# A change to a kernel

A Trainium2 kernel in raw Bass. Each change is traced through the code before it is run; then its result is given, and at the end why.

## The inputs

From the reference program:

~~~python
D_MODEL = 1024
BATCH = 1
SEQ = 256
DEPTH = 2
HEAD_DIM = 64
ATTN_Q_HEADS = 8
ATTN_KV_HEADS = 2
ATTN_GROUP = ATTN_Q_HEADS // ATTN_KV_HEADS
ATTN_WIDTH = ATTN_Q_HEADS * HEAD_DIM
ATTN_KV_WIDTH = ATTN_KV_HEADS * HEAD_DIM
WINDOW = 128
ATTN_BLOCK = 128
RWKV_HEADS = 8
RWKV_WIDTH = RWKV_HEADS * HEAD_DIM
DECAY_LORA = 64
ICLR_LORA = 64
GATE_LORA = 128
RWKV_SIZES = (RWKV_WIDTH, RWKV_WIDTH, RWKV_WIDTH, DECAY_LORA, ICLR_LORA, GATE_LORA)
RWKV_COLS = sum(RWKV_SIZES)
RWKV_LN_EPS = 64e-5
RET_HEADS = 8
RET_WIDTH = RET_HEADS * HEAD_DIM
RET_CHUNK = 128
ROPE_BASE = 10000.0
N_BRANCH = 3
IN_SIZES = (ATTN_WIDTH, ATTN_KV_WIDTH, ATTN_KV_WIDTH, RWKV_COLS,
            RET_WIDTH, RET_WIDTH, RET_WIDTH, RET_WIDTH, N_BRANCH * D_MODEL)
IN_WIDTH = sum(IN_SIZES)
D_FF = -((-8 * D_MODEL) // (3 * 256)) * 256
NORM_EPS = 1e-6
DEPTH_2 = 1
MIX_WIDTH = D_MODEL
MLSTM_WIDTH = MIX_WIDTH // 2
MLSTM_HEADS = 4
MLSTM_HEAD_DIM = MLSTM_WIDTH // MLSTM_HEADS
MLSTM_CHUNK = 128
def setup_inputs(seed=0):
    out = dict(first_inputs(seed))
    for name, value in second_inputs(seed + 1).items():
        if name != "x":
            out[name + "_2"] = value
    return out
def setup_inputs(seed=0):
    import zlib
    import numpy as np
    out = dict(_drawn_inputs(seed))
    spreads = {}
    factors = {'attn_q_norm_g': 8.0,
     'attn_k_norm_g': 8.0,
     'attn_sinks': 29.424,
     'rwkv_w2': 8.0,
     'rwkv_k_k': 7.343,
     'rwkv_k_a': 4.51,
     'rwkv_lnx_g': 4.644,
     'rwkv_lnx_b': 4.991,
     'b_ada_2': 2.696,
     'g_mix_2': 5.49,
     'conv_qk_b_2': 34.292,
     'mlstm_norm_g_2': 8.0,
     'conv_hy_b_2': 3.012,
     'hy_freq_2': 5.851,
     'hyena_norm_g_2': 8.0,
     'g_ffn_2': 5.645,
     'g_final_2': 8.007}
    for name, (base, spread) in spreads.items():
        noise = np.random.default_rng([zlib.crc32(name.encode()), seed]).standard_normal(out[name].shape)
        drawn = base * np.exp(spread * noise) if base else spread * noise
        out[name] = jnp.asarray(drawn.astype(out[name].dtype))
    for name, factor in factors.items():
        out[name] = (out[name] * factor).astype(out[name].dtype)
    return out
~~~

## The kernel

This version passes the check below. Parts that the changes do not touch are left out, as marked.

~~~python
import math
from contextlib import ExitStack
import numpy as np
import concourse.bass as bass
import concourse.mybir as mybir
from concourse.alu_op_type import AluOpType as ALU
F32 = mybir.dt.float32
U32 = mybir.dt.uint32
F32R = mybir.dt.float32r
ACT = mybir.ActivationFunctionType
AX = mybir.AxisListType.X
P = 128
T = 256
TT = T // P
# ... lines 15 to 18 left out
HEADS = 8
HB = HEADS * HD // P
F_FF = 2816
FB = F_FF // P
W_IN = 7680
EPS = 1e-6
# ... lines 25 to 30 stand in the diff
    0, 1, 2, 6, 10, 14, 15, 16, 20, 24, 28, 32, 36)
RW_BLOCKS = 14
H2, DH2 = 4, 128
EXPERTS, CAP, F_E = 16, 32, 2048
IN2 = 3600
RING, SLOT = 3, 4096
# ... lines 37 to 67 left out
BLOCK = 1 << BASE_LEVEL
# ... lines 69 to 75 left out
    before = sum(2 if m in TILED else 1 for m in SPLIT if m < n)
# ... lines 77 to 79 left out
C_ID, C_ONES, C_BD, C_PERM, C_DUP, C_COS, C_SIN = 0, 128, 256, 384, 512, 768, 1024
C_LVL = 1280
C_GRAM = C_LVL + (LEVELS - BASE_LEVEL) * P
C_CAUSAL = C_GRAM + 512
C_BAND = C_CAUSAL + P
# ... lines 85 to 90 left out
D_CS, D_CI, D_MASK, D_Z, D_SEL, D_IOTA, D_TOK, D_NT = 0, 1024, 2048, 3072, 3328, 3840, 4096, 4098
# ... lines 92 to 100 left out
def layer_constants():
# ... lines 102 to 117 left out
        at = C_LVL + (n - BASE_LEVEL) * P
        c[:, at:at + P] = (p // (2 * m) == f // (2 * m)) & (p // m % 2 == 0) & (f // m % 2 == 1)
    for n, keep in enumerate([p > f, p <= f, p < f, p <= f]):
# ... lines 121 to 166 left out
def pack_second(a):
    rows = lambda v: np.concatenate([v, np.zeros((P - v.shape[0],) + v.shape[1:], v.dtype)], axis=0)
    b = a["b_in_2"][0]
    bias = np.concatenate([b[:2048], b[2064:]])
# ... lines 171 to 176 left out
def build(nc, io):
    ctx = ExitStack()
    with ctx:
# ... lines 180 to 196 left out
        small = sb("small", [P, 64])
        tri = sb("tri", [P, 2 * TT * HEADS * P])
        solve_tmp = sb("solve_tmp", [P, 144])
# ... lines 200 to 203 left out
        bias = sb("bias", [P, 4])
        PS = ctx.enter_context(nc.psum_tensor("PS", [P, 8, 512], F32))
        def w_(at, *dims):
            n = 1
            for d in dims:
                n *= d
            v = work[:, at:at + n]
            if len(dims) == 2:
                v = v.rearrange("p (a b) -> p a b", b=dims[1])
            if len(dims) == 3:
                v = v.rearrange("p (a b c) -> p a b c", b=dims[1], c=dims[2])
            if len(dims) == 4:
                v = v.rearrange("p (a b c d) -> p a b c d", b=dims[1], c=dims[2], d=dims[3])
            return v
# ... lines 218 to 229 left out
        ident, ones, bd = con[:, C_ID:C_ID + P], con[:, C_ONES:C_ONES + P], con[:, C_BD:C_BD + P]
        perm = con[:, C_PERM:C_PERM + P]
        epsc, lnxc, onec = bias[:, 0:1], bias[:, 1:2], bias[:, 2:3]
        X1, X2, X3 = (w_(n * 1024, HB, T) for n in range(3))
        W1S = w_(2048, HEADS, P)
        LM, Q1 = (tri[:, n * TT * HEADS * P:(n + 1) * TT * HEADS * P].rearrange("p (u s) -> p u s", s=P) for n in range(2))
        Q0 = w_(0, TT * HEADS, P)
        LP = proj[:, B_K:B_K + 4, :].rearrange("p a b -> p (a b)").rearrange("p (c i) -> p c i", i=BLOCK)
        XB = proj[:, B_LORA:B_LORA + 2, :].rearrange("p a b -> p (a b)").rearrange("p (i c) -> p i c", c=BLOCK // 2)
        KK, AT = w_(3072, HB, T), w_(4096, HB, T)
        AR = w_(5120, HB, TT, 2, P)
        GT, Y = w_(7168, HB, T), w_(8192, HB, T)
        GM = w_(9216, HEADS, 3 * P)
        SHIFT = w_(0, RW_BLOCKS, T)
        VTOK, BKT = w_(13312, TT, 512), w_(14336, 2, 512)
        RHS, U, ST = w_(2048, HEADS, HD), w_(2560, HEADS, HD), w_(15872, HB, 2, HD)
        MID, SC, MIDE = small[:, 0:8].rearrange("p (a b) -> p a b", b=TT), small[:, 8:12], small[:, 12:16]
        MX, MM, SK, SUM = small[:, 16:24], small[:, 24:32], small[:, 32:40], small[:, 40:48]
        ATS, SCO, PT = w_(0, 5, T), w_(9216, 1024), w_(10240, HEADS, P)
        KDUP, VATT = w_(1280, 2, T), w_(1792, TT, P)
        DEC, SM = tri[:, 0:HEADS * 3 * P].rearrange("p (h s) -> p h s", s=3 * P), w_(3072, HEADS, 3 * P)
        ROT = w_(12288, HB, T)
        GATED = w_(6144, HB, T)
        VRET, XR = w_(14336, TT, 512), w_(14336, HB, T)
        SQ, STD, RSTD = w_(5120, KD, T), w_(0, T), w_(256, T)
# ... lines 255 to 286 left out
        mod_rows = w_(15360, 512)
# ... lines 288 to 309 left out
        layer_sems = range(z_ready.num, oc_ready.num + 1)
        assert sorted(s.num for s in L.values()) == list(layer_sems)
# ... lines 312 to 322 left out
        def hrow(h):
            return slice(HD * (h % 2), HD * (h % 2) + HD)
        def matrix(t, h):
            return HEADS * t + HEADS // 2 * (h % 2) + h // 2
        c2 = w_(12288, D_WORK)
        c3 = cond.rearrange("p k n -> p (k n)")[:, 0:D_N - D_WORK]
        p2 = w_(16384, P2_N)
# ... lines 330 to 333 left out
        MASK2 = c2[:, D_MASK:D_MASK + 1024]
        FILT, KF = w_(0, TT, 4, 512), w_(4096, TT, 2, 2, 512)
        HYW3, DELTA = w_(8192, 2048), w_(10240, 2048)
        YF = w_(10240, TT, 2, 512)
        TMP = w_(8192, 4, 512)
        WIN = proj[:, 56:60, :].rearrange("p a b -> p (a b)").rearrange("p (a b) -> p a b", b=512)
        ZTOK = WIN
# ... lines 341 to 353 stand in the diff
        XS = proj[:, 8:24, :].rearrange("p e (k s) -> p e k s", s=CAP)
        XSE = proj[:, 24, :].rearrange("p (k s) -> p k s", s=CAP)
        PICK = rounded("pick", "proj", 25 * T, [TT, 512])
        GE = proj[:, 29, :]
        flat = lambda a: proj[:, a:a + 2, :].rearrange("p a b -> p (a b)")
        HSE, HE, HTE, YE = flat(32), flat(34), flat(36), flat(38)
# ... lines 360 to 368 left out
        E2F = w_(0, 4, T)
        G_STAT = stat[:, 0:4 * TT]
        more_slots = w_(0, 4, SLOT)
# ... lines 372 to 381 left out
            return tri[:, 0:SLOT] if at == RING else more_slots[:, at - RING - 1, :]
        def place_full(m):
            return place_sems[PLACES[turn(m) % RING_E]]
        def expert_full(pair, m):
            return PLACE_BASE[PLACES[turn(m) % RING_E]] + 16 * (PAIR * EXPERT_SLOTS // RING_E * pair + turn(m) // RING_E + 1)
        def first_slot(m):
# ... lines 388 to 394 stand in the diff
            moe_sum vec2 out_done place6 place7 h2_scaled z_conv ye_last""".split()
        again = list(L.values())
# ... lines 397 to 403 stand in the diff
         moe_sum, vec2, out_done, place6, place7, h2_scaled, z_conv, ye_last) = (S[n] for n in names2)
        BASE2 = START + LAYERS * LAYER_BLOCKS
        FULL2 = 32 * LAYERS * LAYER_SLOTS // RING
        place_sems = ring_full + [place6, place7]
        PLACE_BASE = [FULL2 + 32 * 5, FULL2 + 32 * 3, FULL2 + 32 * 4] + [0] * (RING_E - RING)
        def out_place(n):
# ... lines 410 to 414 left out
        def second_sync(sp, load, by_rows):
# ... lines 416 to 480 left out
            for n, last in enumerate(OUT_ENDS):
                k = slice(OUT_ENDS[n - 1] + 1 if n else 0, last + 1)
# ... lines 483 to 487 left out
        def second_tensor(pe):
            nt = nc.tensor
            def token_sums(bank, x, lo=0, hi=2, last=2):
                for t in range(TT):
                    for k in range(lo, hi):
                        mm = nt.matmul(PS[:, bank + t, 0:1], x[:, k, P * t:P * (t + 1)], ones[:, 0:1], start=(k == 0), stop=(k == last - 1))
                return mm
            def token_rows(bank):
                for t in range(TT):
                    mm = nt.transpose(PS[:, bank, T + P * t:T + P * (t + 1)], N_STAT[:, t:t + 1].broadcast_to([P, P]), ident)
                mm.then_inc(ss2, 1)
            def four_columns(bank, src, signal):
                for b in range(4):
                    for t in range(TT):
                        c = TT * b + t
                        mm = nt.matmul(PS[:, bank, c:c + 1], src[:, b, P * t:P * (t + 1)], ones[:, 0:1], start=True, stop=True)
                mm.then_inc(signal, 1)
            def four_rows(bank, n):
                pe.wait_ge(r_rs, n)
                for b in range(4):
                    for t in range(TT):
                        c, at = TT * b + t, T * (b % 2) + P * t
                        mm = nt.transpose(PS[:, bank + b // 2, at:at + P], G_STAT[:, c:c + 1].broadcast_to([P, P]), ident)
                mm.then_inc(r_wide, 1)
            def product(q, weight, moving, kn, n_blocks=2, m=P, scaled=None):
                if q >= 2:
                    if q - 2 < 16:
                        pe.wait_ge(act2, q - 1)
# ... lines 516 to 563 left out
            def mlstm():
                pe.wait_ge(act2, 8)
                pe.wait_ge(kf_out, 6)
                for t in range(TT):
                    for b in range(H2):
                        mm = nt.transpose(PS[:, 4 + t, P * b:P * (b + 1)], proj[:, 8 + b, P * t:P * (t + 1)], ident)
                mm.then_inc(m_tr, 1)
# ... lines 571 to 604 stand in the diff
                n = q - 16
                for k in range(lo, hi):
                    at = 2048 * (n % 2) + 256 * k + P * b
                    mm = nt.matmul(PS[:, OUT_BANK[n], T * b:T * (b + 1)], ring[:, out_place(n), at:at + P], hT[:, k, :],
                                   start=(k == 0), stop=(k == KD - 1))
# ... lines 610 to 625 stand in the diff
                            mm = nt.matmul(PS[:, 2 + 2 * kt + s, :], CS[:, t, s, P * kt:P * (kt + 1)], ZTOK[:, t, :], start=(t == 0), stop=(t == 1))
                        return mm
                    for kt in range(TT):
                        if kt == 1:
                            pe.wait_ge(cat_ready if o else m_h, 1 if o else H2)
                        spectrum(kt, 0)
# ... lines 632 to 652 left out
                for k in range(KD):
                    nt.matmul(PS[:, 5, 0:EXPERTS], mod[:, 24 + k:25 + k].broadcast_to([P, P]), wrt[:, k, :], start=(k == 0), stop=(k == KD - 1))
                for odd in range(2):
                    for half in range(2):
                        c = EXPERTS + 4 * odd
                        nt.matmul(PS[64 * half:64 * half + 64, 5, c:c + 4], ident[:, odd::2], mod[:, 24 + half:32:2], start=True, stop=True)
                pe.wait_ge(r_sq, 2)
                four_columns(2, E2F, r_ss)
            def out():
# ... lines 662 to 664 left out
                pe.wait_ge(act2, 16)
# ... lines 666 to 683 left out
            def route():
# ... lines 685 to 691 left out
                def turned_tokens(lo, hi):
                    for i in range(lo, hi):
                        t, g = i // 2, i % 2
                        for b in range(4):
                            mm = nt.transpose(PS[:, 4 + i, P * b:P * (b + 1)], TOKENS[:, 4 * g + b, P * t:P * (t + 1)], ident)
# ... lines 697 to 699 left out
                for t in range(TT):
                    mm = nt.transpose(PS[0:EXPERTS, 3, P * t:P * (t + 1)], LOG[:, t, :], ident)
# ... lines 702 to 707 left out
                nt.matmul(PS[:, 3, :], ones[0:EXPERTS, :], DIAG[0:EXPERTS, :], start=True, stop=True).then_inc(row_ready, 1)
                pe.wait_ge(topk_done, 2)
                for a in range(2):
                    mm = nt.matmul(PS[:, 2, EXPERTS * a:EXPERTS * (a + 1)], REP[:, a, :, :].rearrange("p a b -> p (a b)"),
                                   ident[0:EXPERTS, 0:EXPERTS], start=True, stop=True)
# ... lines 713 to 733 left out
            def turned(e):
                pe.wait_ge(he_ready, e + 1)
                for c in range(4):
                    mm = nt.transpose(PS[:, 4, P * c:P * (c + 1)], HE[:, c::4], ident)
# ... lines 738 to 760 left out
            def scatter(lo, hi):
                for b in range(lo, hi):
                    src = (YE, YE2)[b // 4]
# ... lines 764 to 837 left out
        def second_scalar(act):
            na = nc.scalar
            def root(n):
                act.wait_ge(ss2, (1, 3, 4)[n - 1])
                at = (2, 6, 2)[n - 1]
                na.activation(N_STAT, PS[:, at:at + TT, 0], ACT.Sqrt, bias=epsc, scale=1.0 / D).then_inc(std2, 1)
            def shifted():
                for k in range(KD):
                    act.wait_ge(h2_scaled, k + 1)
                    na.activation(hT[:, k, :], hT[:, k, :], ACT.Identity, bias=mod[:, k:k + 1]).then_inc(h2_ready, 1)
            def four_roots(n):
                act.wait_ge(r_ss, n)
                na.activation(G_STAT, PS[:, 2, 0:4 * TT], ACT.Sqrt, bias=epsc, scale=1.0 / P).then_inc(r_std, 1)
# ... lines 851 to 853 left out
            def proj_out(lo, hi):
                for q in range(lo, hi):
                    act.wait_ge(block_done, BASE2 + q + 1)
                    at = IN2_BLOCKS[q // 2]
                    for b in range(2):
                        if at is None:
                            n = 2 * (q % 2) + b
                            ins = na.activation(G4[0:H2, n, :], PS[0:H2, q % 2, T * b:T * (b + 1)], ACT.Identity,
                                                bias=p2[0:H2, P2_BG + n:P2_BG + n + 1])
                        else:
                            n = at + 2 * (q % 2) + b
                            ins = na.activation(proj[:, n, :], PS[:, q % 2, T * b:T * (b + 1)], ACT.Sigmoid if at == 12 else ACT.Identity,
                                                bias=p2[:, P2_BIN + n:P2_BIN + n + 1])
                    ins.then_inc(act2, 1)
            def filter_windows(lo, hi):
                for i in range(lo, hi):
# ... lines 870 to 872 left out
                    na.activation(WIN[:, i % 2, :], DELTA[:, 512 * c:512 * (c + 1)], ACT.Exp, scale=c3[:, D_NT - D_WORK + t:D_NT - D_WORK + t + 1]).then_inc(f_win, 1)
            def filter_spectra(lo, hi):
                for i in range(lo, hi):
                    o, s, kt = i // 4, i // 2 % 2, i % 2
                    act.wait_ge(kf_ready, i + 1)
                    na.activation(KF[:, kt, o, s, :], PS[:, 4 + i % 4, :], ACT.Copy).then_inc(kf_out, 1)
# ... lines 879 to 892 left out
            na.activation(LF[0:H2], LF[0:H2], ACT.Exp, scale=-1.0).then_inc(ln_rows, 1)
            act.wait_ge(ln_rows, 1)
            na.activation(LF[0:H2], LF[0:H2], ACT.Ln, bias=onec[0:H2, :]).then_inc(ln_rows, 1)
# ... lines 896 to 898 left out
            proj_out(7, 8)
            filter_spectra(4, 8)
            act.wait_ge(m_tr, 1)
            for t in range(TT):
                na.activation(VT2[:, t, :], PS[:, 4 + t, :], ACT.Copy).then_inc(m_out, 1)
            act.wait_ge(rows_ready, 2)
# ... lines 905 to 916 stand in the diff
                    act.wait_ge(z_tr, 2 * o + t + 1)
                    na.activation(ZTOK[:, t, :], PS[:, 6 + t if o else (7, 0)[t], :], ACT.Copy).then_inc(z_out, 1)
                if o == 0:
                    act.wait_ge(m_h, H2)
                    na.activation(E2F, HS2, ACT.Square).then_inc(r_sq, 1)
                    four_roots(1)
            four_roots(2)
            na.activation(LOG_SHIFT, PS[:, 5, 0:EXPERTS], ACT.Copy)
            na.activation(TOKEN_SHIFT, PS[:, 5, EXPERTS:EXPERTS + KD], ACT.Copy)
# ... lines 926 to 929 left out
            na.activation(bias[:, 3:4], onec, ACT.Exp)
            act.wait_ge(rt_max, 1)
            na.activation(LOG, LOG, ACT.Exp).then_inc(rt_exp, 1)
# ... lines 933 to 937 left out
            na.activation(IG.rearrange("p a b -> p (a b)"), PS[:, 2, 0:32], ACT.Copy).then_inc(ix_out, 1)
            for k in range(KD):
                act.wait_ge(xs_psum, k + 1)
                na.activation(XS[:, :, k, :], banks(4 + k % 4, 1, EXPERTS, CAP), ACT.Identity, bias=TOKEN_SHIFT[:, 4 * (k % 2) + k // 2:4 * (k % 2) + k // 2 + 1]).then_inc(xs_out, 1)
            with act.Fori(0, EXPERTS) as e:
# ... lines 943 to 945 left out
                na.activation(HTE, PS[:, 4, :], ACT.Copy).then_inc(ht_out, 1)
            na.activation(bias[:, 3:4], onec, ACT.Sqrt)
            for n in range(4):
                x = slice(2 * n, 2 * n + 2)
                act.wait_ge(moe_sum, n + 1)
                na.activation(SQ2[:, x, :], xT[:, x, :], ACT.Square).then_inc(sq2, 1)
                if n == 0:
                    act.wait_ge(expert_slots, EXPERT_SLOTS * (EXPERTS + 1))
                    na.activation(YE2, PS[:, 4, :], ACT.Copy).then_inc(ye_last, 1)
            root(3)
        def second_vector(dve):
            nv = nc.vector
            count = [0]
            def link(ins):
                count[0] += 1
                ins.then_inc(vec2, 1)
                dve.wait_ge(vec2, count[0])
            def add_squares(sq, n):
                x = slice(2 * n, 2 * n + 2)
# ... lines 965 to 971 left out
            def token_roots(n):
                dve.wait_ge(std2, n)
                return nv.reciprocal(N_STAT, N_STAT)
# ... lines 975 to 1002 left out
            def conv(dst, src, w, b, lo, hi, blocks):
                tap = lambda i, j: p2[:, w + blocks * j + i:w + blocks * j + i + 1]
                u = lambda i: proj[:, src + i, :]
# ... lines 1006 to 1015 left out
                if src == 0:
# ... lines 1017 to 1019 left out
            def mlstm():
                f = G4[0:H2, 1::2, :]
                i_ = G4[0:H2, 0::2, :]
                lf, bb, aa, nm, emr, zer = (a[0:H2] for a in (LF, BB, AA, NM, EMR, ZER))
                dve.wait_ge(act2, 6)
# ... lines 1025 to 1031 left out
                link(nv.tensor_tensor_scan(bb[:, 1, ::-1], zer[:, 0, :], lf[:, 1, ::-1], 0.0, ALU.add, ALU.add))
                link(nv.tensor_tensor(aa, i_, bb, ALU.subtract))
                link(nv.tensor_tensor_scan(nm[:, 0, :], zer[:, 0, :], aa[:, 0, :], NEG, ALU.add, ALU.max))
                nv.tensor_tensor_scan(nm[:, 1, ::-1], zer[:, 0, :], aa[:, 1, ::-1], NEG, ALU.add, ALU.max).then_inc(rows_ready, 1)
                dve.wait_ge(rows_ready, 1)
                link(nv.tensor_tensor(emr, bb, nm, ALU.add))
# ... lines 1038 to 1068 stand in the diff
                dve.wait_ge(r_std, n)
                nv.reciprocal(G_STAT, G_STAT).then_inc(r_rs, 1)
            def group_norm(n, x, gain, at, gate):
                dve.wait_ge(r_wide, n)
                wide = banks((4, 6)[n - 1], 2, 4, T)
                for b in range(4):
                    ins = nv.scalar_tensor_tensor(hT[:, at + b, :], x[:, b, :], p2[:, gain + b:gain + b + 1], wide[:, b, :], ALU.mult, ALU.mult)
# ... lines 1076 to 1080 left out
            def hyena():
                z = HX2[:, 8:12, :]
                dve.wait_ge(m_h, H2)
                for o in range(2):
                    for kt in range(TT):
                        dve.wait_ge(u2_ready, TT * o + kt + 1)
                        x, f = PS[:, 2 + 2 * kt:4 + 2 * kt, :], KF[:, kt, o, :, :]
                        for n, (a, b) in enumerate(((0, 0), (1, 1), (0, 1), (1, 0))):
# ... lines 1089 to 1095 left out
                    for half in range(2):
# ... lines 1097 to 1102 left out
                        nv.tensor_tensor(zh, zh, HX2[:, 4 * o + half:4 * o + 4:2, :], ALU.mult).then_inc(z_ready2, 1)
                        dve.wait_ge(z_ready2, 2 * o + half + 1)
# ... lines 1105 to 1108 left out
                    if o == 0:
                        dve.wait_ge(act2, 16)
# ... lines 1111 to 1119 left out
            def low_tokens(lo, hi):
                for i in range(lo, hi):
                    t, c = i // 2, slice(512 * (i % 2), 512 * (i % 2) + 512)
# ... lines 1123 to 1125 left out
            def route():
                m, s = ST4[:, 0:TT], ST4[:, TT:2 * TT]
                wide = lambda a: a.unsqueeze(2).broadcast_to([P, TT, EXPERTS])
# ... lines 1129 to 1134 left out
                nv.tensor_tensor(LOG, LOG, wide(m), ALU.subtract).then_inc(rt_max, 1)
# ... lines 1136 to 1138 left out
                link(nv.reciprocal(s, s))
                nv.tensor_tensor(LOG, LOG, wide(s), ALU.mult).then_inc(rt_prob, 1)
# ... lines 1141 to 1157 left out
                eye = ident[0:EXPERTS, 0:EXPERTS].unsqueeze(2).broadcast_to([EXPERTS, EXPERTS, CAP])
                nv.tensor_tensor(DIAG[0:EXPERTS, :].rearrange("p (e s) -> p e s", s=CAP), eye,
                                 IDXF.unsqueeze(1).broadcast_to([EXPERTS, EXPERTS, CAP]), ALU.mult).then_inc(diag_ready, 1)
                for a, src in enumerate((IDXF, VAL)):
                    ins = nv.tensor_copy(REP[:, a, :, :], src.unsqueeze(1).broadcast_to([EXPERTS, 4, CAP]))
# ... lines 1163 to 1229 left out
            for n, last in enumerate(OUT_ENDS):
                k = slice(OUT_ENDS[n - 1] + 1 if n else 0, last + 1)
                wide = PS[:, 4, T:2 * T].unsqueeze(1).broadcast_to([P, k.stop - k.start, T])
                nv.tensor_tensor(hT[:, k, :], hT[:, k, :], wide, ALU.mult).then_inc(h2_ready, 1)
        block = ctx.enter_context(nc.Block())
        @block.sync
        def _(sp):
            def load(slot, pieces):
                for dst, src in pieces:
                    sp.dma_start(dst, src).then_inc(ring_full[slot], 16)
# ... lines 1240 to 1279 left out
        def _(pool):
            pool.memset(bias[:, 0:1], EPS).then_inc(bias_set, 1)
            pool.memset(bias[:, 1:2], LNX_EPS).then_inc(bias_set, 1)
            pool.memset(bias[:, 2:3], 1.0).then_inc(bias_set, 1)
            for l in range(LAYERS):
# ... lines 1285 to 1290 left out
                pool.memset(w_(9216, 2048), 0.0).then_inc(gm_zero, 1)
                pool.wait_ge(block_done, done(l, N_PROJ - 1))
                pool.memset(w_(9216 + 2048, 1024), 0.0).then_inc(gm_zero, 1)
# ... lines 1294 to 1306 left out
        def _(pe):
# ... lines 1308 to 1520 left out
            def rwkv_grams(t):
# ... lines 1522 to 1529 left out
                for h in range(HEADS):
                    bk = 2 + h % 2 + 2 * (h // 2 % 2)
# ... lines 1532 to 1537 left out
            def rwkv_levels(l):
# ... lines 1539 to 1541 left out
                for lev in range(BASE_LEVEL, LEVELS):
                    last = lev == LEVELS - 1
                    for pair in range(0, GROUPS, 2):
# ... lines 1545 to 1552 left out
                        for g in (pair, pair + 1):
# ... lines 1554 to 1557 left out
                            for i in range(4):
                                bk, c = 2 + 2 * (g % 2) + i // 2, 2 * P * (i % 2)
# ... lines 1560 to 1651 left out
            def rwkv_norm_and_retention(l):
                def scores(lo, hi):
                    for i in range(lo, hi):
                        h = SCORE_HEADS[i]
                        o, b, bk = hrow(h), h // 2, 2 + h % 2 + 2 * (h // 2 % 2)
# ... lines 1657 to 1679 left out
                for h in range(HEADS):
# ... lines 1681 to 1683 left out
                    bk, c = 2 + b // 2, T * (b % 2)
# ... lines 1685 to 1694 left out
            def mix(l, br, lo, hi):
                src, at, ready = ((proj, B_AQ, oa_out), (Y, 0, ob_ready), (proj, B_RQ, oc_ready))[br]
# ... lines 1697 to 1787 left out
        def _(act):
# ... lines 1789 to 1798 left out
            def high_weights(l, *slots):
                for n in slots:
# ... lines 1801 to 1806 left out
                    na.activation(high(n)[:, w], ring[:, n % RING, w], ACT.Copy).then_inc(high_ready, 1)
# ... lines 1808 to 1822 left out
            def norm_root(m):
                act.wait_ge(ss_ready, m + 1)
                na.activation(STD, PS[:, 2, 0:T], ACT.Sqrt, bias=epsc, scale=1.0 / D).then_inc(std_ready, 1)
# ... lines 1826 to 1829 left out
            def lora_outputs():
                for n, (dst, col) in enumerate(((X1, PL_W0), (AT, PL_A0))):
                    act.wait_ge(lora_done, n + 1)
                    for b in range(HB):
                        na.activation(dst[:, b, :], PS[:, 2 + 2 * n + b // 2, T * (b % 2):T * (b % 2 + 1)], ACT.Sigmoid,
                                      bias=par[:, col + b:col + b + 1]).then_inc(lora_out, 1)
                act.wait_ge(lora_done, 3)
                for n in range(2):
                    na.activation(GT[:, 2 * n:2 * n + 2, :].rearrange("p a b -> p (a b)"), PS[:, 6 + n, :], ACT.Copy).then_inc(lora_out, 1)
            def rwkv_prep():
# ... lines 1840 to 1842 left out
                for t in range(TT):
                    na.activation(VTOK[:, t, :], PS[:, 4 + t, :], ACT.Copy).then_inc(tok_out, 1)
            def rwkv_exponentials():
                act.wait_ge(cum_ready, 2)
                na.activation(X1[:, :, :], X1[:, :, :], ACT.Exp, scale=-KAPPA).then_inc(exps_ready, 1)
                na.activation(X3[:, :, :], X2[:, :, :], ACT.Exp, scale=-KAPPA).then_inc(exps_ready, 1)
                act.wait_ge(exps_ready, 2)
                na.activation(X2[:, :, :], X2[:, :, :], ACT.Exp, scale=KAPPA).then_inc(exps_ready, 1)
                na.activation(MIDE, MID[:, :, 1], ACT.Exp, scale=-KAPPA).then_inc(exps_ready, 1)
            def rwkv_decayed():
                act.wait_ge(tok_ready, 2)
                for n in range(2):
                    na.activation(BKT[:, n, :], PS[:, 6 + n, :], ACT.Copy).then_inc(tok_out, 1)
            def rwkv_blocks_transposed(t):
                act.wait_ge(tq_ready, t + 1)
                for n in range(2):
                    g = 2 * t + n
                    na.activation(Q0[:, 4 * g:4 * g + 4, :].rearrange("p a b -> p (a b)"), PS[:, 6 + n, :], ACT.Copy).then_inc(q0_ready, 1)
            def rwkv_chunk(t):
# ... lines 1862 to 1864 left out
                for odd in range(2):
                    na.activation(RHS[:, odd::2, :], banks(6 + odd, 1, HB, HD), ACT.Copy).then_inc(rhs_out, 1)
                act.wait_ge(u_ready, t + 1)
                na.activation(U[:, :, :].rearrange("p a b -> p (a b)"), PS[:, 2, :], ACT.Copy).then_inc(u_out, 1)
                act.wait_ge(y_ready, t + 1)
                na.activation(Y[:, :, P * t:P * (t + 1)], banks(3, 1, HB, P), ACT.Copy).then_inc(y_out, 1)
            def rwkv_norm():
                act.wait_ge(vr_ready, 1)
                for t in range(TT):
                    na.activation(VRET[:, t, :], PS[:, t, :], ACT.Copy).then_inc(vr_out, 1)
                act.wait_ge(ln_ss, 2)
                na.activation(LN_STAT, PS[:, 6, 0:4 * HB], ACT.Sqrt, bias=lnxc, scale=1.0 / HD).then_inc(ln_std, 1)
            def attention(l):
                act.wait_ge(att_ss, 1)
                na.activation(ATT_STAT, PS[:, 2, 0:4 * (HB + 1)], ACT.Sqrt, bias=epsc, scale=1.0 / HD).then_inc(att_std, 1)
                act.wait_ge(att_tr, 1)
                na.activation(VATT[:, :, :].rearrange("p a b -> p (a b)"), PS[:, 6, 0:T], ACT.Copy).then_inc(att_kv, 1)
# ... lines 1882 to 1884 left out
                na.activation(KDUP[:, :, :].rearrange("p a b -> p (a b)"), PS[:, 5, :], ACT.Copy).then_inc(att_kv, 1)
                proj_out(l, 21, 22)
                tile_highs(l, 24)
                for r, (t, heads) in enumerate(ROUNDS):
                    act.wait_ge(sc_max, r + 1)
                    na.activation(SCO, SCO, ACT.Exp).then_inc(sc_exp, 1)
                    na.activation(SK[:, 0:len(heads)], SK[:, 0:len(heads)], ACT.Exp).then_inc(sc_exp, 1)
# ... lines 1892 to 1896 left out
                    na.activation(PT[:, :, :].rearrange("p a b -> p (a b)"), banks(6, 2), ACT.Copy).then_inc(pt_out, 1)
# ... lines 1898 to 1900 left out
                    na.activation(proj[:, B_AQ + b0:B_AQ + b1, P * t:P * (t + 1)],
                                  PS[:, 4, P * b0:P * b1].rearrange("p (a b) -> p a b", b=P), ACT.Copy).then_inc(oa_out, 1)
            def retention():
                act.wait_ge(oc_psum, 1)
                na.activation(proj[:, B_RQ:B_RQ + HB, :].rearrange("p a b -> p (a b)"), banks(2, 2), ACT.Copy).then_inc(oc_out, 1)
                act.wait_ge(oc_ss, 1)
                na.activation(OC_STAT, PS[:, 2, 0:4 * HB], ACT.Sqrt, bias=epsc, scale=1.0 / HD).then_inc(oc_std, 1)
# ... lines 1908 to 1928 left out
            for lo, hi in FIRST_COLUMNS:
# ... lines 1930 to 1932 left out
                na.activation(first_columns(high_0, lo, hi), first_columns(ring[:, 0, :], lo, hi), ACT.Copy).then_inc(high_ready, 1)
# ... lines 1934 to 2004 left out
        def _(dve):
            nv = nc.vector
            count = [0]
            def link(ins):
                count[0] += 1
                ins.then_inc(vec_order, 1)
                dve.wait_ge(vec_order, count[0])
# ... lines 2012 to 2048 left out
            def norm_scale(m):
                dve.wait_ge(std_ready, m + 1)
                nv.reciprocal(RSTD, STD).then_inc(rstd_ready, 1)
# ... lines 2052 to 2078 left out
            def rwkv_prep(l):
# ... lines 2080 to 2095 left out
                nv.tensor_tensor(x2c, x2c, mid.unsqueeze(2).broadcast_to([P, 8, P]), ALU.subtract).then_inc(cum_ready, 1)
# ... lines 2097 to 2121 left out
            def rwkv_triangles(t):
                mask = con[:, C_GRAM:C_GRAM + P].bitcast(U32).unsqueeze(1).broadcast_to([P, 4, P])
                dve.wait_ge(lm_zero, 1)
                dve.wait_ge(l_ready, t + 1)
                for n in range(2):
                    nv.copy_predicated(LM[:, HEADS * t + 4 * n:HEADS * t + 4 * n + 4, :], mask, banks(4 + 2 * t + n, 1, 4, P)).then_inc(l_taken, 1)
            def diagonal_blocks(lo, hi):
                dve.wait_ge(l_taken, GROUPS)
                for n in range(lo, hi):
                    c = slice(BLOCK * n, BLOCK * (n + 1))
                    src = LM[c, :, c].rearrange("p u c -> p c u").unsqueeze(2).broadcast_to([BLOCK, BLOCK, 2, TT * HEADS])
# ... lines 2133 to 2153 left out
            def rwkv_grams(t):
# ... lines 2155 to 2158 left out
                mask = con[:, C_GRAM + P:C_GRAM + 4 * P].bitcast(U32)
                for h in range(HEADS):
# ... lines 2161 to 2163 left out
                    nv.copy_predicated(GM[:, h, :], mask, PS[:, 2 + h % 2 + 2 * (h // 2 % 2), 0:3 * P]).then_inc(gram_taken, 1)
# ... lines 2165 to 2212 left out
            def attention(l):
# ... lines 2214 to 2246 left out
                for rnd, (t, heads) in enumerate(ROUNDS):
                    n, w = len(heads), P * (t + 1)
                    s = SCO.rearrange("p (a b) -> p a b", b=w)
                    wide = lambda a: a[:, 0:n].unsqueeze(2).broadcast_to([P, n, w])
                    mask = con[:, C_BAND:C_BAND + w] if t else con[:, C_CAUSAL:C_CAUSAL + P]
# ... lines 2252 to 2268 left out
                    nv.tensor_tensor(s, s, wide(SUM), ALU.mult).then_inc(p_ready, 1)
# ... lines 2270 to 2281 left out
            def rwkv_norm_and_retention(l):
                def scores(lo, hi):
# ... lines 2284 to 2477 left out
~~~

## The check

Each version is built for the chip and then run in the instruction-level simulator with its race detector on. The run must end, and the outputs must be finite and agree with the reference within bounds. A version can fail by a data race, a semaphore race, a deadlock, NaN or inf, wrong values, a read of memory that it has not written, or a refusal by the build. The simulator fills memory that was never written with NaN and refuses most reads of bytes that still belong to an earlier tile.

## Change 1, to the kernel above

~~~diff
--- before.py
+++ after.py
@@ -25,6 +25,7 @@
 LNX_EPS = 64e-5
 KAPPA = math.exp(-0.5)
 NEG = -1e30
+BIG = 3e38
 QKV, RW, RET0, GATE0 = 0, 768, 2560, 4608
 IN_ORDER = [512, 1024, 1536, 2048, 0] + list(range(2560, W_IN, 512))
 B_AK, B_AV, B_R, B_K, B_V, B_LORA, B_GD, B_AQ, B_RQ, B_RK, B_RV, B_RG, B_GATE = (
@@ -341,13 +342,16 @@
         YT_BANK = [6, 0, 7, 1]
         OUT_BANK = [3, 1, 0, 1]
         OUT_ENDS = [3, 5, 7]
-        E2, EMS, NUM = w_(0, 2, TT, T), w_(1024, 2, T), w_(1536, 2, T)
+        E2, SMASK, NUM = w_(0, 2, TT, T), w_(1024, 2, 2, P), w_(1536, 2, T)
+        ON_DIAGONAL, OFF_DIAGONAL = slice(0, 4, 3), slice(1, 7, 5)
         HS2 = w_(2048, H2, T)
         LF, BB = (tri[:, n * 512:(n + 1) * 512].rearrange("p (a b) -> p a b", b=T) for n in range(2))
         VT2 = proj[:, 48:52, :].rearrange("p a b -> p (a b)").rearrange("p (a b) -> p a b", b=512)
         G4 = proj[:, 52:56, :]
         AA, NM, EMR, ZER = (proj[:, b:b + 2, :] for b in (0, 2, 4, 6))
-        ACOL = small[:, 0:16].rearrange("p (d t h) -> p d t h", t=TT, h=H2)
+        COLS = solve_tmp[:, 0:32]
+        ACOL, ECOL = (COLS[:, c:c + 16].rearrange("p (d t h) -> p d t h", t=TT, h=H2) for c in (0, 16))
+        RCOL = solve_tmp[:, 32:36]
         gs1, gs2 = small[:, 16:24], small[:, 24:32]
         QK2, HX2 = proj[:, 28:36, :], proj[:, 36:48, :]
         tok_high, tok_low = rounded("tok_high", "proj", 0, [TT, D]), rounded("tok_low", "proj", 49 * T, [TT, D])
@@ -388,7 +392,7 @@
             return m + 1 if m < EXTRA else m
         names2 = """two_loaded f_hid f_arg f_sin f_abs f_win f_h f_filt f_sum kf_ready kf_out
             sq2 ss2 std2 h2_ready act2 dve2 conv_ready conv_act gate_rows ln_rows rows_ready em_rows
-            m_tr m_out m_s m_em m_emo m_arg m_exp m_w m_num m_h
+            m_tr m_out m_s m_em m_den m_rs m_exp m_w m_num m_h
             z_tr z_out u2_ready yf_ready yt_ready z_ready2 r_sq r_ss r_std r_rs r_wide cat_ready
             tok2 tok2_out tok2_low rt_logit rt_max rt_exp rt_prob rt_tr topk_done ix_ready ix_out diag_ready row_ready pick_ready xs_psum xs_out
             expert_slots xs_staged ge_ready hs_ready he_ready ht_ready ht_out ye_ready scattered
@@ -397,7 +401,7 @@
         S = {n: again[i - 1] if 0 < i <= len(again) else sem(n) for i, n in enumerate(names2)}
         (two_loaded, f_hid, f_arg, f_sin, f_abs, f_win, f_h, f_filt, f_sum, kf_ready, kf_out,
          sq2, ss2, std2, h2_ready, act2, dve2, conv_ready, conv_act, gate_rows, ln_rows, rows_ready, em_rows,
-         m_tr, m_out, m_s, m_em, m_emo, m_arg, m_exp, m_w, m_num, m_h,
+         m_tr, m_out, m_s, m_em, m_den, m_rs, m_exp, m_w, m_num, m_h,
          z_tr, z_out, u2_ready, yf_ready, yt_ready, z_ready2, r_sq, r_ss, r_std, r_rs, r_wide, cat_ready,
          tok2, tok2_out, tok2_low, rt_logit, rt_max, rt_exp, rt_prob, rt_tr, topk_done, ix_ready, ix_out, diag_ready, row_ready, pick_ready, xs_psum, xs_out,
          expert_slots, xs_staged, ge_ready, hs_ready, he_ready, ht_ready, ht_out, ye_ready, scattered,
@@ -571,34 +575,59 @@
                 project(8, 9)
                 pe.wait_ge(m_out, 2)
                 pe.wait_ge(rows_ready, 2)
-                for d in range(2):
-                    for t in range(TT):
-                        at = 4 * (2 * d + t)
-                        mm = nt.transpose(PS[:, 5, at:at + 4], AA[0:H2, d, P * t:P * (t + 1)], ident[0:H2, 0:H2])
+                for n, src in enumerate((AA, EMR)):
+                    if n:
+                        pe.wait_ge(em_rows, 1)
+                    for d in range(2):
+                        for t in range(TT):
+                            at = 16 * n + 4 * (2 * d + t)
+                            mm = nt.transpose(PS[:, 5, at:at + 4], src[0:H2, d, P * t:P * (t + 1)], ident[0:H2, 0:H2])
                 mm.then_inc(m_tr, 1)
-                pe.wait_ge(em_rows, 1)
                 pe.wait_ge(conv_act, 1)
                 pe.wait_ge(kf_out, 8)
                 for h in range(H2):
                     if h:
-                        pe.wait_ge(m_h, h)
+                        pe.wait_ge(m_exp, h)
                     sel = c2[0:H2, D_SEL + P * h:D_SEL + P * (h + 1)]
-                    nt.matmul(PS[:, 3, :], sel, NM[0:H2, :, :].rearrange("p a b -> p (a b)"), start=True, stop=True)
-                    nt.matmul(PS[:, 4, :], sel, EMR[0:H2, :, :].rearrange("p a b -> p (a b)"), start=True, stop=True).then_inc(m_em, 1)
+                    nt.matmul(PS[:, 3, :], sel, NM[0:H2, :, :].rearrange("p a b -> p (a b)"), start=True, stop=True).then_inc(m_em, 1)
                     for j in range(TT):
                         mm = nt.matmul(PS[:, 2, T * j:T * (j + 1)], QK2[:, 4 + h, P * j:P * (j + 1)], QK2[:, h, :], start=True, stop=True)
                     mm.then_inc(m_s, 1)
                     project(9 + 2 * h, 10 + 2 * h)
                     pe.wait_ge(m_w, h + 1)
+                    if h:
+                        pe.wait_ge(m_h, h)
                     for d in range(2):
-                        for j in range(TT):
-                            nt.matmul(PS[:, 5, T * d:T * (d + 1)], VT2[:, j, P * h:P * (h + 1)], E2[:, d, j, :], start=(j == 0), stop=(j == 1))
+                        for t in range(TT):
+                            c, reach = TT * d + t, range(t, TT) if d else range(t + 1)
+                            for j in reach:
+                                mm = nt.matmul(PS[:, 4, c:c + 1], E2[:, d, j, P * t:P * (t + 1)], ones[:, 0:1],
+                                               start=(j == reach[0]), stop=(j == reach[-1]))
+                    mm.then_inc(m_den, 1)
                     for d in range(2):
-                        for j in range(TT):
-                            mm = nt.matmul(PS[:, 6, T * d:T * (d + 1)], ones, E2[:, d, j, :], start=(j == 0), stop=(j == 1))
-                    mm.then_inc(m_num, 1)
+                        far, near = (1, 0) if d else (0, 1)
+                        nt.matmul(PS[:, 5, T * d:T * (d + 1)], VT2[:, far, P * h:P * (h + 1)], E2[:, d, far, :], start=True, stop=False)
+                        mm = nt.matmul(PS[:, 5, T * d + P * near:T * d + P * (near + 1)], VT2[:, near, P * h:P * (h + 1)],
+                                       E2[:, d, near, P * near:P * (near + 1)], start=False, stop=True)
                     if h < H2 - 1:
                         project(10 + 2 * h, 11 + 2 * h)
+                    else:
+                        z_turned(0)
+                    pe.wait_ge(m_rs, h + 1)
+                    for c in range(4):
+                        mm = nt.transpose(PS[:, 6, P * c:P * (c + 1)], RCOL[:, c:c + 1].broadcast_to([P, P]), ident)
+                    mm.then_inc(m_num, 1)
+            def z_turned(o):
+                if o == 0:
+                    pe.wait_ge(z_conv, 1)
+                    pe.wait_ge(act2, 15)
+                for t in range(TT):
+                    for i, b in enumerate((0, 2, 1, 3)):
+                        if o and t == 0 and i % 2 == 0:
+                            pe.wait_ge(z_ready2, i // 2 + 1)
+                        bk = 6 + t if o else (7, 0)[t]
+                        mm = nt.transpose(PS[:, bk, P * b:P * (b + 1)], HX2[:, 8 + b, P * t:P * (t + 1)], ident)
+                    mm.then_inc(z_tr, 1)
             def out_loaded(n):
                 pe.wait_ge(ring_full[out_place(n)], out_full(n))
             def out_part(q, b, lo, hi):
@@ -610,16 +639,8 @@
                 return mm
             def hyena():
                 for o in range(2):
-                    if o == 0:
-                        pe.wait_ge(z_conv, 1)
-                        pe.wait_ge(act2, 15)
-                    for t in range(TT):
-                        for i, b in enumerate((0, 2, 1, 3)):
-                            if o and t == 0 and i % 2 == 0:
-                                pe.wait_ge(z_ready2, i // 2 + 1)
-                            bk = 6 + t if o else (7, 0)[t]
-                            mm = nt.transpose(PS[:, bk, P * b:P * (b + 1)], HX2[:, 8 + b, P * t:P * (t + 1)], ident)
-                        mm.then_inc(z_tr, 1)
+                    if o:
+                        z_turned(1)
                     def spectrum(kt, t):
                         pe.wait_ge(z_out, 2 * o + t + 1)
                         for s in range(2):
@@ -905,12 +926,15 @@
             na.activation(EMR[0:H2], EMR[0:H2], ACT.Exp, scale=-1.0).then_inc(em_rows, 1)
             proj_out(8, 9)
             act.wait_ge(m_tr, 2)
-            na.activation(small[:, 0:16], PS[:, 5, 0:16], ACT.Copy).then_inc(m_out, 1)
+            na.activation(COLS, PS[:, 5, 0:32], ACT.Copy).then_inc(m_out, 1)
+            act.wait_ge(m_out, 3)
             for h in range(H2):
                 act.wait_ge(m_em, h + 1)
-                na.activation(EMS.rearrange("p a b -> p (a b)"), PS[:, 4, :], ACT.Copy).then_inc(m_emo, 1)
-                act.wait_ge(m_arg, h + 1)
-                na.activation(E2, E2, ACT.Exp).then_inc(m_exp, 1)
+                for d in range(2):
+                    for j in range(TT):
+                        lo, hi = (0, P * (j + 1)) if d else (P * j, T)
+                        ins = na.activation(E2[:, d, j, lo:hi], PS[:, 3, T * d + lo:T * d + hi], ACT.Exp, bias=ACOL[:, d, j, h:h + 1])
+                ins.then_inc(m_exp, 1)
                 proj_out(9 + 2 * h, min(11 + 2 * h, 16))
             for o in range(2):
                 for t in range(TT):
@@ -1038,31 +1062,33 @@
                 nv.tensor_scalar(nm, nm, -1.0, None, ALU.mult).then_inc(rows_ready, 1)
                 dve.wait_ge(rows_ready, 2)
                 dve.wait_ge(m_out, 3)
-                e1 = E2.rearrange("p d j t -> p (d j t)")
+                e_diagonal, mask = (x.rearrange("p d (q s) -> p d q s", s=P)[:, :, ON_DIAGONAL, :]
+                                    for x in (E2.rearrange("p d j t -> p d (j t)"), MASK2.rearrange("p (d n) -> p d n", d=2)))
+                e_beside = E2.rearrange("p d j t -> p (d j t)").rearrange("p (q s) -> p q s", s=P)[:, OFF_DIAGONAL, :]
+                scores = PS[:, 2, :].rearrange("p (q s) -> p q s", s=P)
+                rcol, wide = RCOL.rearrange("p (d t) -> p d t", t=TT), PS[:, 6, :]
                 for h in range(H2):
-                    dve.wait_ge(m_em, h + 1)
+                    dve.wait_ge(m_s, h + 1)
                     for d in range(2):
-                        for j in range(TT):
-                            ins = nv.tensor_scalar(E2[:, d, j, :], PS[:, 3, T * d:T * (d + 1)], ACOL[:, d, j, h:h + 1], 0.0, ALU.add, ALU.min)
-                    ins.then_inc(m_arg, 1)
+                        ins = nv.scalar_tensor_tensor(SMASK[:, d, :, :], scores[:, ON_DIAGONAL, :], DH2 ** -0.5, mask[:, d, :, :], ALU.mult, ALU.mult)
+                    link(ins)
                     dve.wait_ge(m_exp, h + 1)
-                    link(nv.tensor_tensor(e1, e1, MASK2, ALU.mult))
-                    dve.wait_ge(m_s, h + 1)
-                    e3 = E2.rearrange("p d j t -> p d (j t)")
-                    nv.scalar_tensor_tensor(e3, PS[:, 2, :].unsqueeze(1).broadcast_to([P, 2, 512]), DH2 ** -0.5, e3, ALU.mult, ALU.mult)\
-                        .then_inc(m_w, 1)
+                    for d in range(2):
+                        nv.scalar_tensor_tensor(e_diagonal[:, d, :, :], e_diagonal[:, d, :, :], BIG, SMASK[:, d, :, :], ALU.min, ALU.mult)
+                    nv.scalar_tensor_tensor(e_beside, scores[:, 1:3, :], DH2 ** -0.5, e_beside, ALU.mult, ALU.mult).then_inc(m_w, 1)
                     lo, hi = max(4 * h - 2, 0), min(4 * h + 2, 12)
                     dve.wait_ge(act2, 8 + hi // 2)
                     conv(HX2, 16, P2_CHW, P2_CHB, lo, hi, 12)
                     if h == H2 - 1:
                         dve.sem_inc(z_conv, 1)
+                    dve.wait_ge(m_den, h + 1)
+                    den = PS[:, 4, 0:4].rearrange("p (d t) -> p d t", t=TT)
+                    link(nv.scalar_tensor_tensor(rcol, den, -1.0, ECOL[:, :, :, h], ALU.mult, ALU.max))
+                    link(nv.tensor_tensor(rcol, den, rcol, ALU.max))
+                    nv.reciprocal(rcol, rcol).then_inc(m_rs, 1)
                     dve.wait_ge(m_num, h + 1)
-                    dve.wait_ge(m_emo, h + 1)
-                    ems = EMS.rearrange("p a b -> p (a b)")
                     num = NUM.rearrange("p a b -> p (a b)")
-                    link(nv.scalar_tensor_tensor(num, PS[:, 6, :], -1.0, ems, ALU.mult, ALU.max))
-                    link(nv.tensor_tensor(num, PS[:, 6, :], num, ALU.max))
-                    link(nv.reciprocal(num, num))
+                    link(nv.tensor_copy(num, wide))
                     link(nv.tensor_tensor(num, PS[:, 5, :], num, ALU.mult))
                     nv.tensor_tensor(HS2[:, h, :], NUM[:, 0, :], NUM[:, 1, :], ALU.add).then_inc(m_h, 1)
             def group_roots(n):
~~~

### Trace

1. Hunks in order.
- Constant `BIG = 3e38`.
- Buffers: `EMS` becomes `SMASK` at work 1024..1536. Slices `ON_DIAGONAL` and `OFF_DIAGONAL` are added. `COLS`, `ACOL`, `ECOL` and `RCOL` are placed in `solve_tmp` columns 0..35 (`ACOL` was in `small`).
- Semaphores `m_emo`, `m_arg` become `m_den`, `m_rs`, in both lists at the same positions.
- PE mlstm: EMR is transposed into bank 5, columns 16..31; `den` goes to bank 4; numerators go to bank 5 with a full block and a half block; `RCOL` is transposed into bank 6; `z_turned(0)` is called at h=3.
- PE hyena: the z transposes move into `z_turned`.
- ACT: `COLS` copy, a wait, and four biased Exp calls per head.
- DVE: `SMASK`, `e_diagonal`, `e_beside`, `RCOL` and the copy of `wide`.

2. Space and bounds. `solve_tmp = sb("solve_tmp", [P, 144])` holds columns 0..35. `SMASK` has 2·2·128 = 512 elements, so it ends at 1536 where `NUM` begins. `E2` is 0..1024. Nothing overlaps. Lines that might alias `solve_tmp` later are left out.

3. Which blocks of E2 are written? ACT uses `(0, P * (j + 1)) if d else (P * j, T)`. For d=0, j=0 writes 0..256 and j=1 writes 128..256. For d=1, j=0 writes 0..128 and j=1 writes 0..256. In eight 128-wide blocks (q = 4d+2j+t), q=2 and q=5 are not written.
PE reads for `den`: d=0,t=0 takes j=0; d=0,t=1 takes j=0,1; d=1,t=0 takes j=0,1; d=1,t=1 takes j=1. These are q=0,1,3 and 4,6,7.
Numerators: d=0 has far=0 over all of T (q=0,1) and near=1 on 128..256 (q=3). d=1 has far=1 over T (q=6,7) and near=0 on 0..128 (q=4). No read touches q=2 or 5.

4. Do the DVE slices pair the right blocks? `slice(0, 4, 3)` gives 0 and 3: (j0,t0) and (j1,t1) in each d. `slice(1, 7, 5)` gives 1 and 6: d0(j0,t1) and d1(j1,t0). `scores[:, 1:3, :]` gives (j0,t1) and (j1,t0) in that order. All six needed blocks receive the score factor, and each shape is [P,2,P]. Each scalar_tensor_tensor has at most one PSUM input, within the Trainium skill's limit in "PSUM — Partial Sum Buffer".

5. Does dropping the old `min 0` give NaN? In the permitted region the argument is aa[s] minus a running maximum that includes s, hence at most about 0. In the masked half of a diagonal block it may be positive, and Exp might reach +inf. Then `BIG, SMASK[:, d, :, :], ALU.min, ALU.mult` makes it at most 3e38 first and multiplies by a SMASK of zero, giving 0. The adjacent blocks are wholly permitted (s before t for d=0, after for d=1), so they need no mask. No NaN arises; whether an intermediate inf occurs at all depends on the gate values.

6. Accumulation in bank 5. For d=0, far with start=True clears the bank's written-bits and sets columns 0..255; near with start=False adds on 128..255, whose bits are set. For d=1, far with start=True clears the bits of the whole bank but no data, so the finished columns 0..255 survive; near adds on 256..383. The stop flag covers only part of the far columns; the skill says `last_mm` has no observable effect.
In bank 4, each one-column group finishes before the next start. Both are right because the groups run one after another.

7. Orientation of `den` and the reciprocal. The stationary E2 block is [s,t] and ones is [s,1], so the output is [t,1] at c=2d+t, matching `RCOL` (d t) and `ECOL` (d t h). `ECOL` columns are 16+4(2d+t)+h, as the transposes write them with `at = 16 * n + 4 * (2 * d + t)`. `RCOL[:, c:c + 1].broadcast_to([P, P])` transposed puts token p's reciprocal at column 128c+p on every partition, matching bank 5's layout. max(den, max(-den, e)) is the old denominator.

8. `COLS` readiness. PE waits `em_rows` 1 before transposing EMR; ACT issues that Exp before its own `m_tr` 2 wait, so there is no cycle. `m_tr` still receives one increment there. ACT copies 32 columns, giving `m_out` 3, and now waits for 3 before using `ACOL` as its bias; DVE also waits for 3 before `ECOL`. Closed.

9. Reuse across heads, h=0, 1, 3.
- Bank 3: PE waits `m_exp` h before rewriting NM.
- Bank 2: scores h-1 are last read by the instruction that raises `m_w` to h, which PE waited on in the previous trip.
- E2: ACT's Exp for h waits `m_em` h+1, raised by a matmul that follows the h-1 numerators; the skill states that matmuls complete in program order. DVE's writes for h-1 precede through `m_w`.
- Bank 4: DVE's reads precede `m_rs`, which PE waits on before the next trip.
- Banks 5 and 6: `pe.wait_ge(m_h, h)` precedes all rewrites; `m_h` follows the PSUM reads.
- `RCOL`: PE's read raises `m_num`, which DVE awaits before the next head.
- First use: `pe.wait_ge(m_out, 2)` frees bank 4 and `pe.wait_ge(kf_out, 8)` frees banks 6 and 7. Bank 5's `COLS` read is before `m_w` 1, because DVE awaited `m_out` 3.

10. DVE links. `SMASK` is read after `link(ins)`. `rcol` passes through two links, then the reciprocal. `NUM` is linked after the copy and the multiply. The three final E2 products write disjoint blocks, and `m_w` sits on the last of them.

11. Can the moved z transposes deadlock? At h=3 PE has done project(15), `den` and the numerators, and waits `z_conv` 1 and `act2` 15. DVE at h=3 needs `m_s` 4, `m_exp` 4 and `act2` 8+12//2 = 14, then increments `z_conv` before waiting on `m_den`. ACT's proj_out(13,15) at h=2 gives `act2` 15, using project(13) and project(14), both issued by PE at h=2; project(14) stands before the `m_rs` wait.
Middle trip h=1: conv needs `act2` 11, provided by proj_out(9,11) of h=0; project(10) precedes `m_rs` 1. No cycle remains.

12. Banks for the earlier z. Transposes go to banks 7 and 0. Bank 0's last projection is q=14, read by `act2` 15; bank 7 is free after `kf_out` 8. ACT reads them after its head loop on `z_tr`. hyena's kt=0 uses banks 2 and 3: `m_w` 4 covers bank 2 and transitively `m_exp` 4 covers bank 3. kt=1 still waits `m_h` H2 before 4 and 5. Whatever PE does between mlstm and hyena is left out.

13. Semaphores. The two replaced names keep their slots; `m_den` has PE increments and a DVE wait, `m_rs` DVE increments and a PE wait, each to 4. The clearing of reused layer semaphores is left out; the first new use comes in the second part.

14. No fault was found. The riskiest new access is the unclamped Exp in the masked half of the diagonal blocks, closed by the `ALU.min, ALU.mult` line with `BIG`; next is the half-width accumulation in bank 5, closed by the start=True on the full-width far matmul. The forecast is that the version passes. The remaining doubt lies in unseen aliases of `solve_tmp` and in how an intermediate inf is treated.

Verdict before the run: it passes the check (chance of passing: 85 in 100).

### Result

The version produced NaN or inf.

~~~text
NonfiniteError: dt.float32@PS_set+1536:[[4096, 128], [1, 256]]_acted has 2002 nonfinite elements, 6.109619140625%
~~~

## Trying a fix

`PS_set+1536:[[4096, 128], [1, 256]]_acted` is an activation result: 1536 = 3·512 is bank 3, column 0, and 256 columns fit only d=0, j=0. There 2002 of 128·256 = 32768 elements (6.1096 per cent) are nonfinite. The change removed `ALU.add, ALU.min` and lets Exp take `NM` plus `ACOL` directly. For a masked pair with s after t, the running maximum omits s, so the argument is positive and overflows. Step 5 allowed that inf and relied on `BIG`, but the run stops at Exp. The three sibling calls share the slip. A repair must bound the argument before Exp. Relu of the negated sum, then Exp with scale -1, gives exp(min(x, 0)) on ACT alone, without another semaphore name; it needs a negated `ACOL` and an ordered in-place step.

~~~diff
--- before.py
+++ after.py
@@ -588,5 +588,5 @@
                 for h in range(H2):
                     if h:
-                        pe.wait_ge(m_exp, h)
+                        pe.wait_ge(m_exp, 2 * h)
                     sel = c2[0:H2, D_SEL + P * h:D_SEL + P * (h + 1)]
                     nt.matmul(PS[:, 3, :], sel, NM[0:H2, :, :].rearrange("p a b -> p (a b)"), start=True, stop=True).then_inc(m_em, 1)
@@ -927,5 +927,6 @@
             proj_out(8, 9)
             act.wait_ge(m_tr, 2)
-            na.activation(COLS, PS[:, 5, 0:32], ACT.Copy).then_inc(m_out, 1)
+            na.activation(COLS[:, 0:16], PS[:, 5, 0:16], ACT.Identity, scale=-1.0)
+            na.activation(COLS[:, 16:32], PS[:, 5, 16:32], ACT.Copy).then_inc(m_out, 1)
             act.wait_ge(m_out, 3)
             for h in range(H2):
@@ -934,5 +935,11 @@
                     for j in range(TT):
                         lo, hi = (0, P * (j + 1)) if d else (P * j, T)
-                        ins = na.activation(E2[:, d, j, lo:hi], PS[:, 3, T * d + lo:T * d + hi], ACT.Exp, bias=ACOL[:, d, j, h:h + 1])
+                        ins = na.activation(E2[:, d, j, lo:hi], PS[:, 3, T * d + lo:T * d + hi], ACT.Relu, bias=ACOL[:, d, j, h:h + 1], scale=-1.0)
+                ins.then_inc(m_exp, 1)
+                act.wait_ge(m_exp, 2 * h + 1)
+                for d in range(2):
+                    for j in range(TT):
+                        lo, hi = (0, P * (j + 1)) if d else (P * j, T)
+                        ins = na.activation(E2[:, d, j, lo:hi], E2[:, d, j, lo:hi], ACT.Exp, scale=-1.0)
                 ins.then_inc(m_exp, 1)
                 proj_out(9 + 2 * h, min(11 + 2 * h, 16))
@@ -1073,5 +1080,5 @@
                         ins = nv.scalar_tensor_tensor(SMASK[:, d, :, :], scores[:, ON_DIAGONAL, :], DH2 ** -0.5, mask[:, d, :, :], ALU.mult, ALU.mult)
                     link(ins)
-                    dve.wait_ge(m_exp, h + 1)
+                    dve.wait_ge(m_exp, 2 * h + 2)
                     for d in range(2):
                         nv.scalar_tensor_tensor(e_diagonal[:, d, :, :], e_diagonal[:, d, :, :], BIG, SMASK[:, d, :, :], ALU.min, ALU.mult)
~~~

Relu leaves max(-x, 0), so every Exp result is at most 1, and the zero mask removes the masked ones. `m_exp` now rises twice a head, reaching 8; ACT waits for the odd count, PE and DVE for the even one. `ECOL` keeps its sign. The risks are a left-out use of `m_exp` or `ACOL`, and a second fault behind the stop, most likely in the half-width group of bank 5. Both look less likely than a pass. Chance of passing: 83 in 100.

The patched version passed the check.

The run confirms that the clamped argument passes and that the half-width group in bank 5 holds; the patched version was not run on a chip. The patch cures the overflow on ACT, but gives up the single biased Exp from PSUM: each head takes four Relu and four Exp calls. The min with `BIG` stays but can no longer bind. The statement above that a masked pair's argument is positive and overflows is too wide: the argument can be positive, and at most 2002 of the 128·127/2 = 8128 masked elements of that call overflowed. PE waits for `2 * h`, although the Relu count `2 * h - 1` already frees bank 3.

## Why change 1 failed

The rule comes from the printed check: a version fails by NaN or inf, and the message shows that this checker applies it to the result of an activation, not to the outputs alone. In fp32, exp overflows past roughly 88.7. A min on DVE after `m_exp` comes too late. Before the change, `0.0, ALU.add, ALU.min` on DVE bounded every argument before ACT took the Exp.

On a chip (not run), an inf would become 3e38 and then 0 against the zero in `SMASK`, by the code's arithmetic, so probably only the checker objects.

The trace in hindsight. Step 5 went wrong. It reached the exact place, wrote "Exp might reach +inf", then closed with "No NaN arises; whether an intermediate inf occurs at all depends on the gate values." It assumed that only the product after the min mattered. The check printed above lists "NaN or inf" as a failure without limiting it to the outputs. The code also signalled it: the removed lines clamped with `0.0, ALU.add, ALU.min`, and `BIG = 3e38` as a min has a purpose only if Exp can exceed it. The gate values are not printed, but the removed bound is.

Step 14 named this access as the riskiest and again closed it with the later min, though it left a doubt about how an intermediate inf is treated. Steps 3, 4, 6 and 11 hold, and the patched version passes with the blocks, slices, accumulation and moved transposes that they describe.

To carry over. When a change moves a clamp from before an exponential to after it, bound the argument over every element computed, masked ones included. A later min and zero mask do not help if the checker rejects inf at the instruction that produces it.
